# A change to a kernel

A Trainium2 kernel in raw Bass. Each change is traced through the code before it is run; then its result is given, and at the end why.

## The inputs

From the reference program:

~~~python
D_MODEL = 1024
BATCH = 1
SEQ = 1024
DEPTH = 1
DEC_BATCH = 8
DEC_SEQ = 1
PAST_LEN = 8192
PAGE_SIZE = 128
D_MIX = D_MODEL
C_A = D_MIX // 2
C_B = D_MIX - C_A
HEAD_A = 64
H_A = C_A // HEAD_A
LORA_DECAY = 32
LORA_AAA = 32
LORA_GATE = 96
N_SHIFT = 3 * C_A + LORA_DECAY + LORA_AAA + LORA_GATE
N_IN = N_SHIFT + 2 * C_B
SPLIT_A = (C_A, 2 * C_A, 3 * C_A, 3 * C_A + LORA_DECAY, 3 * C_A + LORA_DECAY + LORA_AAA)
CONV_W = 4
LRU_BLOCKS = 8
LRU_BW = C_B // LRU_BLOCKS
LRU_C = 8.0
N_GROUPS = 4
EXP_PER_GROUP = 4
N_EXPERTS = N_GROUPS * EXP_PER_GROUP
TOP_K = 2
D_EXPERT = 256
ALPHA = (2 * DEPTH) ** 0.25
BETA = (8 * DEPTH) ** -0.25
LN_EPS = 1e-5
GN_EPS = 64e-5
kernel_name = "hymba_rwkv7_rglru_hmoe_deepnorm_step"
~~~

The reference program's inputs, by name, type and shape:

~~~text
x_prompt: float32 [1, 1024, 1024]
x_sample: float32 [8, 1, 1024]
c_prompt: float32 [1, 1024]
c_sample: float32 [8, 1024]
state_wkv: float32 [1, 8, 8, 64, 64]
state_shift: float32 [1, 8, 1024]
state_conv: float32 [1, 8, 3, 512]
state_lru: float32 [1, 8, 512]
w_ada: float32 [1, 1024, 6144]
b_ada: float32 [1, 6144]
w_in: float32 [1, 1024, 2720]
mu_shift: float32 [1, 1696]
w0: float32 [1, 512]
w_decay_up: float32 [1, 32, 512]
a0: float32 [1, 512]
w_a_up: float32 [1, 32, 512]
w_g_up: float32 [1, 96, 512]
k_k: float32 [1, 512]
k_a: float32 [1, 512]
r_k: float32 [1, 8, 64]
lnx_gain: float32 [1, 512]
lnx_bias: float32 [1, 512]
conv_w: float32 [1, 4, 512]
conv_b: float32 [1, 512]
w_rgate: float32 [1, 8, 64, 64]
b_rgate: float32 [1, 512]
w_igate: float32 [1, 8, 64, 64]
b_igate: float32 [1, 512]
lru_lambda: float32 [1, 512]
w_out: float32 [1, 1024, 1024]
ln1_gain: float32 [1, 1024]
ln1_bias: float32 [1, 1024]
w_router_group: float32 [1, 1024, 4]
b_router_group: float32 [1, 4]
w_router_expert: float32 [1, 1024, 16]
b_router_expert: float32 [1, 16]
w_exp_gate: float32 [1, 16, 1024, 256]
w_exp_up: float32 [1, 16, 1024, 256]
w_exp_down: float32 [1, 16, 256, 1024]
ln2_gain: float32 [1, 1024]
ln2_bias: float32 [1, 1024]
~~~

## The kernel

This version passes the check below. Parts that the changes do not touch are left out, as marked.

~~~python
from contextlib import ExitStack
import numpy as np
import concourse.bass as bass
from concourse import mybir
ALU = mybir.AluOpType
ACT = mybir.ActivationFunctionType
F32 = mybir.dt.float32
I32 = mybir.dt.int32
U32 = mybir.dt.uint32
AX_X = mybir.AxisListType.X
P = 128
D_MODEL = 1024
KC = D_MODEL // P
SEQ = 1024
DEC = 8
NTOK = SEQ + DEC
NCOL = NTOK + DEC
NJ = 4
HEAD = 64
CHUNK = 64
HALF = 512
GRP = 256
PAD = 3
NEXP = 16
DEXP = 256
ALPHA = 2 ** 0.25
DECAY = float(np.exp(-0.5))
LN_EPS = 1e-5
GN_EPS = 64e-5
COLS = [(0, 348), (348, 348), (696, 344)]
STEPS = 32
TILES = [(i * P, P) for i in range(SEQ // P)] + [(SEQ, DEC)]
(MU_R, MU_K, MU_V, W0, A0, K_K, K_A, R_K, LNX_G, LNX_B, CW0, CW1, CW2, CW3, C_BIAS, B_RG, B_IG,
 LAM) = range(18)
NPRM = 18
ARENA = 53000
class Signal:
    def __init__(self, ctx, nc, name):
        self.sem = ctx.enter_context(nc.semaphore(name))
        self.n = 0
    def on(self, ins, k=1):
        ins.then_inc(self.sem, k)
        self.n += k
def build(nc, x_all, c_t, shift_t, wkv0, conv0, lru0, state_conv, w_ada, b_ada, w_in, w_lo, prm, mu_lo,
          w_wa_up, w_g_up, w_rg, w_ig, w_out, ln_rows, w_rt, b_rt, w_gu, w_dn,
          y_all, wkvp_o, wkvs_o, shift_o, conv_o, convs_o, lru_o):
    q_scr = nc.dram_tensor("q_scr", (6, 32, P), F32, kind="Internal").ap()
    y_scr = nc.dram_tensor("y_scr", (32, P), F32, kind="Internal").ap()
    h2_scr = nc.dram_tensor("h2_scr", (NTOK, D_MODEL), F32, kind="Internal").ap()
    slot_scr = nc.dram_tensor("slot_scr", (STEPS * P, D_MODEL), F32, kind="Internal").ap()
    with ExitStack() as ctx:
        def sb(name, shape, stack=ctx):
            return stack.enter_context(nc.sbuf_tensor(name, shape, F32))
        def sem(name):
            return ctx.enter_context(nc.semaphore(name))
        ps = ctx.enter_context(nc.psum_tensor("ps", [P, 8, 512], F32))
        arena = ctx.enter_context(nc.sbuf_tensor("arena", [P, ARENA], F32))
        at = [0]
        def take(n):
            at[0] += n
            assert at[0] <= ARENA
            return arena[:, at[0] - n:at[0]]
        def v3(ap, a):
            return ap.rearrange("p (a b) -> p a b", a=a)
        hT = v3(take(KC * NCOL), KC)
        yT_at = at[0]
        yT = v3(take(KC * NTOK), KC)
        modT = v3(take(48 * 9), 48)
        ident = take(P)
# ... lines 70 to 76 left out
        before = take(P)
# ... lines 78 to 86 left out
        bada = take(48)
        eps = take(2)
        S = v3(take(2 * P), 2)
# ... lines 90 to 92 left out
        mv = take(2)
        sd = take(1)
        rs = take(1)
# ... lines 96 to 99 left out
        ld_const = sem("ld_const")
        ld_cs = sem("ld_cs")
        ld_prev = sem("ld_prev")
        ld_samp = sem("ld_samp")
        ld_ada = [sem(f"ld_ada{i}") for i in range(2)]
        ld_x = [sem(f"ld_x{i}") for i in range(3)]
        ld_win = [sem(f"ld_win{i}") for i in range(3)]
        ld_lo = sem("ld_lo")
        consts_ready = sem("consts_ready")
        silu_ready = sem("silu_ready")
        cond_tanh = sem("cond_tanh")
        mod_mm = sem("mod_mm")
        mod_out = sem("mod_out")
        var_ready = sem("var_ready")
        sd_ready = sem("sd_ready")
        xn_ready = sem("xn_ready")
        xn_turned = sem("xn_turned")
        ht_dve = sem("ht_dve")
        ht_act = sem("ht_act")
        params_ready = sem("params_ready")
        lam_ln = sem("lam_ln")
        win_mm = sem("win_mm")
# ... lines 122 to 126 left out
        def names(*ns):
            return {n: sem(n) for n in ns}
# ... lines 129 to 140 left out
        SAMP = {}
# ... lines 142 to 189 left out
        chain_a = Signal(ctx, nc, "chain_a")
        chain_p = Signal(ctx, nc, "chain_p")
# ... lines 192 to 194 left out
        win = v3(take(3 * KC * P), 3)
        wa_up = take(512)[0:64]
        g_up = take(512)[0:96]
        rg = v3(take(NJ * P), NJ)
        ig = v3(take(NJ * P), NJ)
        reset = take(HALF)
        work = take(16 * HALF)
        (tmp, lam, cum, eP, eN, aa, kk, k2, bb, AR0, AR1, Bh, Kh, rkp, gg, Y) = (
            work[:, i * HALF:(i + 1) * HALF] for i in range(16))
        AR = work[:, 9 * HALF:11 * HALF].rearrange("p (w t) -> p w t", w=2)
        GB = 5888
        grpb = take(2 * GB)
# ... lines 207 to 213 left out
                def take(n):
                    nonlocal o
                    o += n
                    return grpb[:, o - n:o]
# ... lines 218 to 232 left out
                self.vtok = self.vb[:, 0:256].rearrange("p (a t) -> p a t", a=2)
                self.btok = self.vb[:, 256:512].rearrange("p (a t) -> p a t", a=2)
                self.kflat = take(256)
                self.ktok = self.kflat.rearrange("p (a t) -> p a t", a=2)
                self.rh = self.p_flat[:, 0:256]
            def bank(self, i):
                return ps[:, self.b + i, :]
        grp = [Grp(0), Grp(1)]
        ada = [grpb[:, 2048 * i:2048 * (i + 1)].rearrange("p (k m) -> p k m", k=KC) for i in range(2)]
        xr = [work[:, D_MODEL * i:D_MODEL * (i + 1)] for i in range(3)]
        xn = [work[:, D_MODEL * (3 + i):D_MODEL * (4 + i)] for i in range(2)]
        cs = work[:, 5 * D_MODEL:5 * D_MODEL + 72].rearrange("p (k b) -> p k b", k=KC)
        csg = work[:, 5 * D_MODEL + 72:5 * D_MODEL + 144].rearrange("p (k b) -> p k b", k=KC)
        SN = NJ * DEC
        sq_ = [grpb[:, 4096 + SN * i:4096 + SN * (i + 1)].rearrange("p (j b) -> p j b", j=NJ) for i in range(24)]
        (s_lam, s_a, s_kk, s_t, s_t1, s_g, s_bon, s_y, s_xc, s_tr, s_ti, s_t2, s_hs, s_gl, s_mu) = sq_[:15]
        s_vecs = grpb[:, 5120:5120 + 6 * SN].rearrange("p (q j b) -> p q j b", q=6, j=NJ)
        s_vflat = grpb[:, 5120:5120 + 6 * SN]
        s_qt = grpb[0:32, 5400:5400 + 6 * P]
        s_row = grpb[:, 6200:6200 + 5 * HEAD].rearrange("p (q k) -> p q k", q=5)
# ... lines 253 to 306 left out
        V, A, T, G = nc.vector, nc.scalar, nc.tensor, nc.gpsimd
        HV = {**h, **g_, **samp}
        ROWS2 = (16, 32, 24, 40)
        def pcol(q, j):
            return par[:, q, j:j + 1]
        D_W0, D_A0, D_OKA, D_RG, D_IG, D_ML, D_NML, D_TMP = range(8)
        def dcol(q, j):
            return der[:, q, j:j + 1]
        @block.sync
        def _(sp):
            sp.dma_start(cs, c_t).then_inc(ld_cs, 16)
            for dst, src in ((par, prm), (mu_wa, mu_lo[0:64]), (mu_gd, mu_lo[64:160]), (bada, b_ada),
                             (wa_up, w_wa_up), (g_up, w_g_up)):
                sp.dma_start(dst, src).then_inc(ld_const, 16)
            sp.wait_ge(consts_ready, 1)
            for n in range(2):
                for dst, src in ((rg, w_rg), (ig, w_ig)):
                    r0 = slice(64 * n, 64 * n + 64)
                    sp.dma_start(dst[r0, :, r0], src[:, r0, :].rearrange("j c d -> c j d")).then_inc(ld_const, 16)
            sp.dma_start(hT[:, :, NTOK:NCOL], shift_t).then_inc(ld_prev, 16)
            for i in range(3):
                sp.dma_start(xr[i], x_all[P * i:P * i + P, :]).then_inc(ld_x[i], 16)
            for n in range(24):
                if n >= 2:
                    sp.wait_ge(mod_mm, n - 1)
                sp.dma_start(ada[n % 2].rearrange("p k m -> p (k m)"), w_ada[n]).then_inc(ld_ada[n % 2], 16)
            for i, (r0, rt) in enumerate(TILES[3:]):
                sp.wait_ge(xn_ready, i + 1)
                sp.dma_start(xr[i % 3][0:rt], x_all[r0:r0 + rt, :]).then_inc(ld_x[i % 3], 16)
            sp.wait_ge(mod_mm, 24)
            sp.dma_start(wlo.rearrange("p k m -> p (k m)"), w_lo).then_inc(ld_lo, 16)
            for n in range(5 * NJ):
                if n >= 3:
                    sp.wait_ge(win_mm, 3 * (n - 3 + 2) + 3)
                sp.dma_start(win[:, n % 3, :], w_in[n]).then_inc(ld_win[n % 3], 16)
            for i, (r0, rt) in enumerate(TILES):
                sp.wait_ge(h2_ready, i + 1)
                sp.dma_start(h2_scr[r0:r0 + rt, :], n2[0:rt, i % 2, :]).then_inc(h2_stored[i % 2], 16)
            def load_expert(s, b, gu_used=None, dn_used=None):
                ex = sp.value_load(texp[0:1, bass.ds(s, 1)], min_val=0, max_val=NEXP - 1)
                if gu_used is not None:
                    sp.wait_ge(gu_mm, gu_used)
                sp.dma_start(exgu[b].rearrange("p k f -> p (k f)"),
                             w_gu[bass.ds(ex, 1)].rearrange("a p n -> (a p) n")).then_inc(ld_gu[b], 16)
                if dn_used is not None:
                    sp.wait_ge(dn_mm, dn_used)
                sp.dma_start(exdn[b].rearrange("p c d -> p (c d)"),
                             w_dn[bass.ds(ex, 1)].rearrange("a p n -> (a p) n")).then_inc(ld_dn[b], 16)
            sp.wait_ge(route_ready, 1)
            load_expert(0, 0)
            load_expert(1, 1)
            with sp.Fori(1, STEPS // 2) as i:
                for b in range(2):
                    load_expert(2 * i + b, b, 2 * i + (b - 1), 2 * i + (b - 1))
        @block.gpsimd
        def _(pool):
            def link(ins):
                chain_p.on(ins)
                pool.wait_ge(chain_p.sem, chain_p.n)
            def select(t, pattern, op, base, cm):
                link(G.affine_select(out=t, in_=t, compare_op=op, fill=0.0, base=base, pattern=pattern,
                                     channel_multiplier=cm))
            def same_block(t, size):
                v = t.rearrange("p (n c) -> p n c", c=size)
                select(v, [[-size, P // size], [0, size]], ALU.is_ge, 0, 1)
                select(v, [[size, P // size], [0, size]], ALU.is_ge, size - 1, -1)
            def later_block(t, size):
                v = t.rearrange("p (n c) -> p n c", c=size)
                select(v, [[-size, P // size], [0, size]], ALU.is_ge, -size, 1)
            for t in (rg, ig):
                link(G.memset(t, 0.0))
            link(G.memset(ones, 1.0))
            for t in (ident, blk_ones, mask_dt[:, 0], mask_dt[:, 1], mask_ak[:, 0], mask_d, mask_e, before, valid):
                link(G.memset(t, 1.0))
            link(G.memset(eps[:, 0:1], LN_EPS))
            link(G.memset(eps[:, 1:2], GN_EPS))
            link(G.memset(reset, 1.0))
            link(G.memset(reset.rearrange("p (c t) -> p c t", t=CHUNK)[:, :, 0:1], 0.0))
            for t in (pk, pr, pv, prec, pwa, pgd):
                link(G.memset(t[:, 0:PAD], 0.0))
            select(ident, [[-1, P]], ALU.is_equal, 0, 1)
            same_block(blk_ones, HEAD)
            same_block(mask_dt[:, 0], 16)
            select(mask_dt[:, 0], [[1, P]], ALU.is_gt, 0, -1)
            same_block(mask_dt[:, 1], CHUNK)
# ... lines 392 to 405 left out
            select(tok_id[:, 8:9], [[1, 1]], ALU.is_ge, DEC - 1, -1)
            G.tensor_scalar(blk_mean, blk_ones, 1.0 / HEAD, None, ALU.mult).then_inc(consts_ready, 1)
            pool.wait_ge(ht_dve, 9)
            pool.wait_ge(ht_act, 8)
            pool.dma_start(shift_o, hT[:, :, SEQ - 1:NTOK]).then_inc(outs, 16)
            pool.dma_start(convs_o, state_conv[:, 1:3, :]).then_inc(outs, 16)
            for j in range(NJ):
                pool.wait_ge(win_out, 6 + 15 * j + 12)
                pool.dma_start(conv_o[j], prec[:, PAD + SEQ - 3:PAD + NTOK]).then_inc(outs, 16)
            pool.wait_ge(HV["half_done"], 2 * NJ)
            pool.wait_ge(HV["y_out"], 16)
            pool.dma_start(s_Sf, wkv0).then_inc(ld_samp, 16)
            pool.dma_start(s_conv, conv0).then_inc(ld_samp, 16)
            pool.dma_start(s_lru0, lru0).then_inc(ld_samp, 16)
            pool.wait_ge(*SAMP["s_vrow"])
            pool.dma_start(q_scr.rearrange("q r c -> r q c"), s_qt.rearrange("r (q c) -> r q c", q=6)).then_inc(HV["s_stored"], 16)
            pool.wait_ge(HV["s_stored"], 16)
            flat = q_scr.rearrange("q r c -> q (r c)")
            for n, q in enumerate((0, 1, 2, 4, 5)):
                src = flat[q].rearrange("(r k) -> r k", k=HEAD).unsqueeze(1).to_broadcast([64, 2, HEAD])
                pool.dma_start(s_row[:, n, :], src).then_inc(HV["s_rows"], 16)
            pool.dma_start(s_vr, flat[3].rearrange("(r k) -> r k", k=32)).then_inc(HV["s_rows"], 16)
            pool.wait_ge(*SAMP["s_y"])
# ... lines 429 to 442 left out
            def modulate(i):
                rt = TILES[i][1]
                src = rowb if i < 8 else rows_s
                pool.wait_ge(n2_ready, i + 1)
                link(G.tensor_tensor(n2[0:rt, i % 2, :], n2[0:rt, i % 2, :], src[0:rt, 1, :], ALU.mult))
                G.tensor_tensor(n2[0:rt, i % 2, :], n2[0:rt, i % 2, :], src[0:rt, 2, :], ALU.add).then_inc(h2_ready, 1)
            for i, (r0, rt) in enumerate(TILES):
                if i >= 2:
                    pool.wait_ge(var_ready, 9 + 2 * (i - 2) + 1)
                pool.dma_start(xr2[0:rt, i % 2, :], x_all[r0:r0 + rt, :]).then_inc(ld_x2[i % 2], 16)
                if i:
                    modulate(i - 1)
# ... lines 455 to 458 left out
            def gather(s, b):
                pool.indirect_dma_start(xg[:, b, :], None, h2_scr,
                                        bass.IndirectOffsetOnAxis(perm[:, s:s + 1], 0)).then_inc(ld_xg[b], 16)
# ... lines 462 to 469 left out
                    pool.wait_ge(yg_used, i - 1)
                for a in range(2):
                    pool.indirect_dma_start(yg[i % 2][0:rt, a, :], None, slot_scr,
                                            bass.IndirectOffsetOnAxis(posu[0:rt, a, i:i + 1], 0)).then_inc(ld_yg[i % 2], 16)
            pool.wait_ge(outs, 16 * 9)
        @block.tensor
        def _(pe):
            bank = [ps[:, i, :] for i in range(8)]
            pe.wait_ge(silu_ready, 1)
            for n in range(24):
                pe.wait_ge(ld_ada[n % 2], 16 * (n // 2 + 1))
                if n >= 2:
                    pe.wait_ge(mod_out, n - 1)
                for m in range(2):
                    for k in range(KC):
                        mm = T.matmul(ps[:, n % 2, 16 * m:16 * m + 9], ada[n % 2][:, k, P * m:P * m + P],
                                      csg[:, k, :], start=(k == 0), stop=(k == KC - 1))
                mm.then_inc(mod_mm, 1)
            pe.wait_ge(consts_ready, 1)
            for i, (r0, rt) in enumerate(TILES):
                pe.wait_ge(xn_ready, i + 1)
                if i >= 2:
                    pe.wait_ge(ht_dve, i - 1)
                    pe.wait_ge(ht_act, i - 1)
                for k in range(KC):
                    tr_ = T.transpose(ps[:, 2 + 2 * (i % 2) + k // 4, P * (k % 4):P * (k % 4) + rt],
                                      xn[i % 2][0:rt, P * k:P * k + P], ident[0:rt, 0:rt])
                tr_.then_inc(xn_turned, 1)
            pe.wait_ge(ht_dve, 9)
            pe.wait_ge(ht_act, 8)
            pe.wait_ge(ld_prev, 16)
            def project(n, lhs, rows):
                for c, (c0, w) in enumerate(COLS):
                    if n:
                        pe.wait_ge(win_out, 3 * (n - 1) + c + 1)
                    for k in range(KC):
                        mm = T.matmul(ps[0:rows, c, 0:w], lhs(k), hT[:, k, c0:c0 + w],
                                      start=(k == 0), stop=(k == KC - 1))
                    mm.then_inc(win_mm, 1)
            pe.wait_ge(ld_lo, 16)
            project(0, lambda k: wlo[:, k, 0:64], 64)
            project(1, lambda k: wlo[:, k, 64:160], 96)
            pe.wait_ge(ld_const, 16 * 10)
            for j in range(NJ):
                if j:
                    pe.wait_ge(HV["half_done"], 2 * j)
                for q in range(5):
                    n = 5 * j + q
                    pe.wait_ge(ld_win[n % 3], 16 * (n // 3 + 1))
                    project(n + 2, lambda k: win[:, n % 3, P * k:P * k + P], P)
                for hf in range(2):
                    it = 2 * j + hf
# ... lines 522 to 534 left out
                    T.matmul(bank[0], rg[:, j, :], xc, start=True, stop=True)
                    T.matmul(bank[1], ig[:, j, :], xc, start=True, stop=True).then_inc(HV["gate_mm"], 1)
                    pe.wait_ge(HV["rkp_ready"], it + 1)
                    T.matmul(bank[7], blk_ones, rkp, start=True, stop=True).then_inc(HV["bonus_mm"], 1)
                    pe.wait_ge(HV["prep_done"], it + 1)
                    pe.wait_ge(HV["bonus_out"], it + 1)
                    def heads():
                        for hh in range(2):
                            for a in range(2):
                                yield hh, a, slice(HEAD * hh, HEAD * hh + HEAD)
                    def stage(g, name, waits, products):
                        gi = 2 * it + g
                        for w in waits:
                            pe.wait_ge(HV[w], gi + 1)
                        for out, lhs, rhs in products:
                            mm = T.matmul(out, lhs, rhs, start=True, stop=True)
                        mm.then_inc(HV[name], 1)
                    def unit(g, b):
                        return grp[g].bank(b).rearrange("p (h a t) -> p h a t", h=2, a=2)
                    def zunit(g, b):
                        return grp[g].bank(b).rearrange("p (w a h t) -> p w a h t", w=2, a=2, h=2)
                    def toks(g, a):
                        return slice(grp[g].c0 + P * a, grp[g].c0 + P * a + P)
# ... lines 558 to 569 left out
                    for g in range(2):
                        q = grp[g]
                        pe.wait_ge(HV["ak_out"], 2 * it + g + 1)
                        for a in range(2):
                            for b_, o, src in ((2, 0, AR0[:, toks(g, a)]), (2, 256, Kh[:, toks(g, a)]),
                                               (3, 0, pv[:, t0 + q.c0 + P * a:t0 + q.c0 + P * a + P]),
                                               (3, 256, Bh[:, toks(g, a)])):
                                mm = T.transpose(q.bank(b_)[:, o + P * a:o + P * a + P], src, ident)
                        mm.then_inc(HV["turned"], 1)
                    for g in range(2):
                        q = grp[g]
# ... lines 581 to 686 left out
            for k in range(4 * KC):
# ... lines 688 to 691 left out
                T.transpose(bank[5 + k % 2][0:DEC, P:2 * P], modT[:, ROWS2[k // 8] + k % 8, 1:9],
                            ident).then_inc(row_mm, 1)
            pe.wait_ge(ld_wout, 16 * KC)
            pe.wait_ge(*SAMP["s_done"])
            def turn_h2(i):
# ... lines 697 to 700 left out
                for k in range(KC):
                    mm = T.transpose(ps[:, 4 + k // 4, P * (k % 4):P * (k % 4) + rt],
                                     n2[0:rt, i % 2, P * k:P * k + P], ident[0:rt, 0:rt])
                mm.then_inc(h2_turned, 1)
                pe.wait_ge(h2t_out, i + 1)
                for k in range(KC):
                    mm = T.matmul(ps[0:rt, 6, 20 * i:20 * i + 20], h2t[:, k, 0:rt], wrt[:, k, :],
                                  start=(k == 0), stop=(k == KC - 1))
                mm.then_inc(router_mm, 1)
            pe.wait_ge(ld_late, 16 * 6)
            pe.wait_ge(row_out, 4 * KC)
            for i, (r0, rt) in enumerate(TILES):
                for n in range(2):
                    if i >= 2:
                        pe.wait_ge(wo_out, i - 1)
                    for k in range(KC):
                        mm = T.matmul(ps[0:rt, 2 * (i % 2) + n, :], yT[:, k, r0:r0 + rt],
                                      wout[:, k, 512 * n:512 * n + 512], start=(k == 0), stop=(k == KC - 1))
                    mm.then_inc(wo_mm, 1)
                if i:
                    turn_h2(i - 1)
# ... lines 722 to 730 left out
            def turn_rows(s, b):
                for k in range(KC):
                    mm = T.transpose(ps[:, k // 4, P * (k % 4):P * (k % 4) + P], xg[:, b, P * k:P * k + P], ident)
                mm.then_inc(xg_turned, 1)
            def gate_up(s, b):
                for k in range(KC):
                    mm = T.matmul(ps[:, 2 + b, :], xgt[b][:, k, :], exgu[b][:, k, :], start=(k == 0), stop=(k == KC - 1))
                mm.then_inc(gu_mm, 1)
            def turn_hidden(s, b):
                for c in range(2):
                    mm = T.transpose(ps[:, 4 + b, P * c:P * c + P], hid[:, b, P * c:P * c + P], ident)
                mm.then_inc(hid_turned, 1)
            def down(s, b):
                for n in range(2):
                    for c in range(2):
                        mm = T.matmul(ps[:, 6 + n, :], hidt[b][:, c, :], exdn[b][:, c, 512 * n:512 * n + 512],
                                      start=(c == 0), stop=(c == 1))
                mm.then_inc(dn_mm, 1)
            pe.wait_ge(route_ready, 1)
            pe.wait_ge(ld_xg[0], 16)
# ... lines 751 to 780 left out
            pe.wait_ge(ld_dn[1], 16 * (STEPS // 2))
            down(STEPS, 1)
        @block.scalar
        def _(act):
            def link(ins):
                chain_a.on(ins)
                act.wait_ge(chain_a.sem, chain_a.n)
            act.wait_ge(ld_cs, 16)
            A.activation(csg, cs, ACT.Tanh, scale=0.5).then_inc(cond_tanh, 1)
            act.wait_ge(ld_const, 16 * 10)
            link(A.activation(der[:, D_TMP, :], par[:, LAM, :], ACT.Abs))
            link(A.activation(der[:, D_TMP, :], der[:, D_TMP, :], ACT.Exp, scale=-1.0))
            A.activation(der[:, D_TMP, :], der[:, D_TMP, :], ACT.Ln, bias=ones[:, 0:1]).then_inc(lam_ln, 1)
            for i, (r0, rt) in enumerate(TILES):
                act.wait_ge(var_ready, i + 1)
                if i >= 1:
                    act.wait_ge(xn_ready, i)
                A.activation(sd[0:rt], mv[0:rt, 1:2], ACT.Sqrt, bias=eps[0:rt, 0:1]).then_inc(sd_ready, 1)
                if i < 8:
                    if i == 0:
                        act.wait_ge(mod_out, 8)
                    act.wait_ge(xn_turned, i + 1)
                    for k in range(4, 8):
                        last = A.activation(hT[:, k, r0:r0 + rt], ps[:, 3 + 2 * (i % 2), P * (k - 4):P * (k - 3)],
                                            ACT.Identity, bias=modT[:, k, 0:1], scale=modT[:, 8 + k, 0:1])
                    last.then_inc(ht_act, 1)
            def project_out(n, dst):
                for c, (c0, w) in enumerate(COLS):
                    act.wait_ge(win_mm, 3 * n + c + 1)
                    A.activation(dst[:, PAD + c0:PAD + c0 + w], ps[0:dst.shape[0], c, 0:w], ACT.Copy).then_inc(win_out, 1)
            project_out(0, pwa)
            project_out(1, pgd)
            act.wait_ge(lora_shifted, 1)
            A.activation(pwa[0:32, PAD:PAD + NTOK], pwa[0:32, PAD:PAD + NTOK], ACT.Tanh).then_inc(lora_tanh, 1)
            A.activation(pgd[:, PAD:PAD + NTOK], pgd[:, PAD:PAD + NTOK], ACT.Tanh, scale=0.5).then_inc(lora_tanh, 1)
            act.wait_ge(params_ready, 1)
            for j in range(NJ):
                if j:
                    act.wait_ge(HV["half_done"], 2 * j)
                for q, dst in enumerate((pk, pr, pv, prec, pgate)):
# ... lines 821 to 823 left out
                for hf in range(2):
# ... lines 825 to 830 left out
                    A.activation(lam, ps[:, 3, :], ACT.Tanh, scale=0.5, bias=dcol(D_W0, j))
                    A.activation(aa, ps[:, 4, :], ACT.Tanh, scale=0.5, bias=dcol(D_A0, j)).then_inc(HV["ta_ready"], 1)
                    A.activation(gg, ps[:, 5, :], ACT.Copy).then_inc(HV["g_ready"], 1)
                    act.wait_ge(HV["shifted"], j + 1)
# ... lines 835 to 838 left out
                    link(A.activation(tr, ps[:, 0, :], ACT.Tanh, scale=0.5, bias=dcol(D_RG, j)))
                    A.activation(ti, ps[:, 1, :], ACT.Tanh, scale=0.5, bias=dcol(D_IG, j)).then_inc(HV["gates_tanh"], 1)
                    link(A.activation(t2, tr, ACT.Tanh, scale=dcol(D_ML, j), bias=dcol(D_ML, j)))
                    A.activation(tr, tr, ACT.Exp, scale=dcol(D_NML, j), bias=dcol(D_NML, j)).then_inc(HV["lru_exp"], 1)
                    act.wait_ge(HV["cum_ready"], it + 1)
                    A.activation(eP, cum, ACT.Exp)
# ... lines 845 to 848 left out
                    A.activation(pgate[:, cols], pgate[:, cols], ACT.Gelu_apprx_tanh).then_inc(HV["gelu_ready"], 1)
                    def out(g, name, wait, dst, src):
                        act.wait_ge(HV[wait], 2 * it + g + 1)
                        A.activation(dst, src, ACT.Copy).then_inc(HV[name], 1)
                    def two(g, b):
                        return ps[:, 4 * g + b:4 * g + b + 2, :].rearrange("p b x -> p (b x)")
# ... lines 855 to 879 left out
                    act.wait_ge(HV["var_mm"], it + 1)
                    A.activation(eP, ps[:, 1, :], ACT.Sqrt, bias=eps[:, 1:2]).then_inc(HV["gsd_ready"], 1)
            def tile_act(dst, src, f, scale, bias):
                for j in range(NJ):
                    s_ = dcol(scale, j) if isinstance(scale, int) else scale
                    last = A.activation(dst[:, j, :], src(j), f, scale=s_, bias=dcol(bias, j))
                return last
            def pcols(b_):
                return lambda j: ps[:, b_, DEC * j:DEC * j + DEC]
# ... lines 889 to 906 left out
            act.wait_ge(*SAMP["s_var"])
            A.activation(s_t1.rearrange("p j b -> p (j b)"), ps[:, 4, 0:SN], ACT.Sqrt, bias=eps[:, 1:2]).then_inc(SAMP["s_gsd"][0], 1)
            def h2t_copy(i):
                rt = TILES[i][1]
                act.wait_ge(h2_turned, i + 1)
                if i:
                    act.wait_ge(router_mm, i)
                for n in range(2):
                    last = A.activation(h2t[:, 4 * n:4 * n + 4, 0:rt],
                                        ps[:, 4 + n, :].rearrange("p (k t) -> p k t", k=4)[:, :, 0:rt], ACT.Copy)
                last.then_inc(h2t_out, 1)
            for i, (r0, rt) in enumerate(TILES):
                act.wait_ge(var_ready, 9 + 2 * i + 1)
                A.activation(sd[0:rt], mv[0:rt, 1:2], ACT.Sqrt, bias=eps[0:rt, 0:1]).then_inc(sd_ready, 1)
                act.wait_ge(var_ready, 9 + 2 * i + 2)
                A.activation(sd[0:rt], mv[0:rt, 1:2], ACT.Sqrt, bias=eps[0:rt, 0:1]).then_inc(sd_ready, 1)
                if i:
                    h2t_copy(i - 1)
# ... lines 925 to 930 left out
            def rows_copy(s, b):
                act.wait_ge(xg_turned, s + 1)
                A.activation(xgt[b].rearrange("p k t -> p (k t)"), ps[:, 0:2, :].rearrange("p b x -> p (b x)"),
                             ACT.Copy).then_inc(xgt_out, 1)
            def hidden(s, b):
                act.wait_ge(gu_mm, s + 1)
                A.activation(sil, ps[:, 2 + b, 0:DEXP], ACT.Silu).then_inc(silu_out, 1)
            def hidden_copy(s, b):
                act.wait_ge(hid_turned, s + 1)
                A.activation(hidt[b].rearrange("p c t -> p (c t)"), ps[:, 4 + b, 0:DEXP], ACT.Copy).then_inc(hidt_out, 1)
            def store(s, b):
                act.wait_ge(ys_out, s + 1)
                act.dma_start(slot_scr.rearrange("(s p) d -> s p d", p=P)[bass.ds(s, 1)].rearrange("s p d -> (s p) d"),
                              ys[:, b, :]).then_inc(slot_stored[b], 16)
# ... lines 945 to 948 left out
            def act_step(s, b, more):
                hidden(s, b)
                if more:
                    rows_copy(s + 1, 1 - b)
                hidden_copy(s, b)
                store(s - 1, 1 - b)
# ... lines 955 to 961 left out
            for i, (r0, rt) in enumerate(TILES):
                act.wait_ge(var_ready, 27 + i + 1)
                A.activation(sd[0:rt], mv[0:rt, 1:2], ACT.Sqrt, bias=eps[0:rt, 0:1]).then_inc(sd_ready, 1)
                act.wait_ge(y_ready, i + 1)
                act.dma_start(y_all[r0:r0 + rt, :], fz[0:rt, i % 2, :]).then_inc(y_stored[i % 2], 16)
            act.wait_ge(y_stored[0], 16 * 5)
            act.wait_ge(y_stored[1], 16 * 4)
        @block.vector
        def _(dve):
            def link(ins):
                chain_v.on(ins)
                dve.wait_ge(chain_v.sem, chain_v.n)
            def done(ins, s_, n):
                ins.then_inc(s_, 1)
                dve.wait_ge(s_, n)
            TT, TS, STT = V.tensor_tensor, V.tensor_scalar, V.scalar_tensor_tensor
            dve.wait_ge(cond_tanh, 1)
            link(STT(out=csg, in0=csg, scalar=1.0, in1=cs, op0=ALU.add, op1=ALU.mult))
            done(TS(csg, csg, 0.5, None, ALU.mult), silu_ready, 1)
            dve.wait_ge(ld_const, 16 * 10)
            dve.wait_ge(consts_ready, 1)
            link(TS(bada[:, 8:24], bada[:, 8:24], 1.0, None, ALU.add))
            link(TS(bada[:, 32:48], bada[:, 32:48], 1.0, None, ALU.add))
            for d_, q_, m_ in ((D_W0, W0, 0.5), (D_A0, A0, 0.5), (D_RG, B_RG, 0.5), (D_IG, B_IG, 0.5)):
                link(TS(der[:, d_, :], par[:, q_, :], m_, None, ALU.mult))
            link(TS(der[:, D_OKA, :], par[:, K_A, :], -1.0, 1.0, ALU.mult, ALU.add))
            dve.wait_ge(lam_ln, 1)
            link(TS(der[:, D_ML, :], par[:, LAM, :], -1.0, 0.0, ALU.mult, ALU.max))
            link(TT(der[:, D_ML, :], der[:, D_ML, :], der[:, D_TMP, :], ALU.add))
            link(TS(der[:, D_ML, :], der[:, D_ML, :], 4.0, None, ALU.mult))
            done(TS(der[:, D_NML, :], der[:, D_ML, :], -1.0, None, ALU.mult), params_ready, 1)
            def moments(src, rt, s_, n):
                link(V.bn_stats(st[0:rt, 0, :], src[:, 0:512]))
                link(V.bn_stats(st[0:rt, 1, :], src[:, 512:1024]))
                done(V.bn_aggr(mv[0:rt], st[0:rt]), s_, n)
            def mod_rows(n):
                dve.wait_ge(mod_mm, n + 1)
                src = ps[:, n % 2, 0:32].rearrange("p (m b) -> p m b", m=2)[:, :, 0:9]
                TT(modT[:, 2 * n:2 * n + 2, :], src, bada[:, 2 * n:2 * n + 2].unsqueeze(2).to_broadcast([P, 2, 9]),
                   ALU.add).then_inc(mod_out, 1)
            for n in range(24):
                mod_rows(n)
            dve.wait_ge(mod_out, 24)
            def ht_tile(i):
                r0, rt = TILES[i]
                dve.wait_ge(xn_turned, i + 1)
                if i < 8:
                    for k in range(4):
                        last = TS(hT[:, k, r0:r0 + rt], ps[:, 2 + 2 * (i % 2), P * k:P * k + P],
                                  modT[:, 8 + k, 0:1], modT[:, k, 0:1], ALU.mult, ALU.add)
                else:
                    for b_ in range(2):
                        src = ps[:, 2 + 2 * (i % 2) + b_, :].rearrange("p (k t) -> p k t", k=4)[:, :, 0:DEC]
                        dst = hT[:, 4 * b_:4 * b_ + 4, SEQ:NTOK]
                        link(TT(dst, src, modT[:, 8 + 4 * b_:12 + 4 * b_, 1:9], ALU.mult))
                        last = TT(dst, dst, modT[:, 4 * b_:4 * b_ + 4, 1:9], ALU.add)
                last.then_inc(ht_dve, 1)
            for i, (r0, rt) in enumerate(TILES):
                dve.wait_ge(ld_x[i % 3], 16 * (i // 3 + 1))
                x_ = xr[i % 3][0:rt]
                moments(x_, rt, var_ready, i + 1)
                dve.wait_ge(sd_ready, i + 1)
                link(V.reciprocal(rs[0:rt], sd[0:rt]))
                if i >= 2:
                    dve.wait_ge(xn_turned, i - 1)
                done(TS(xn[i % 2][0:rt], x_, mv[0:rt, 0:1], rs[0:rt], ALU.subtract, ALU.mult), xn_ready, i + 1)
                if i:
                    ht_tile(i - 1)
            ht_tile(8)
            def shift(b_, o, n, mu, rows=P):
                link(TT(tmp[0:rows, 0:n], b_[:, o - 1:o - 1 + n], b_[:, o:o + n], ALU.subtract))
                return STT(out=b_[:, o:o + n], in0=tmp[0:rows, 0:n], scalar=mu, in1=b_[:, o:o + n],
                           op0=ALU.mult, op1=ALU.add)
            S0, S1 = PAD + SEQ, PAD + NTOK
            dve.wait_ge(win_out, 6)
            for b_, mu, rows in ((pwa, mu_wa, 64), (pgd, mu_gd, 96)):
                link(shift(b_, PAD + HALF, HALF, mu, rows))
                link(shift(b_, PAD, HALF, mu, rows))
                link(TT(tmp[0:rows, 0:DEC], b_[:, S1:S1 + DEC], b_[:, S0:S1], ALU.subtract))
                link(STT(out=b_[:, S0:S1], in0=tmp[0:rows, 0:DEC], scalar=mu, in1=b_[:, S0:S1], op0=ALU.mult,
                         op1=ALU.add))
            V.memset(rs, 0.0).then_inc(lora_shifted, 1)
            dve.wait_ge(lora_tanh, 2)
            done(TS(pgd[:, PAD:S1], pgd[:, PAD:S1], 0.5, 0.5, ALU.mult, ALU.add), lora_ready, 1)
# ... lines 1046 to 1105 left out
                    def banks2(g, b_, w):
                        return ps[:, 4 * g + b_:4 * g + b_ + 2, 0:w]
                    def four(m):
                        return m.unsqueeze(1).to_broadcast([P, 4, P])
                    def v4(ap):
                        return ap.rearrange("p h a t -> p (h a) t")
# ... lines 1112 to 1174 left out
                    link(TT(Y, Y, eP, ALU.mult))
                    link(TS(Y, Y, pcol(LNX_G, j), pcol(LNX_B, j), ALU.mult, ALU.add))
                    link(TT(Y, Y, rkp, ALU.add))
                    dve.wait_ge(HV["g_ready"], n1)
                    if hf:
                        link(V.tensor_copy(sfin[:, j, :], S[:, 0, :]))
                    done(TT(yT[:, j, HALF * hf:HALF * hf + HALF], Y, gg, ALU.mult), HV["half_done"], n1)
            def pb(q):
                return par[:, q, :].unsqueeze(2).to_broadcast([P, NJ, DEC])
            dve.wait_ge(ld_samp, 16 * 3)
            link(TT(s_xc, s_conv[:, :, 0, :], pb(CW0), ALU.mult))
            for m in (1, 2, 3):
                link(TT(s_kk, s_conv[:, :, m, :] if m < 3 else pxs, pb(CW0 + m), ALU.mult))
                link(TT(s_xc, s_xc, s_kk, ALU.add))
            done(TT(s_xc, s_xc, pb(C_BIAS), ALU.add), *SAMP["s_conv"])
            k_, r_, v_ = psm[:, 0], psm[:, 1], psm[:, 2]
            link(TT(s_kk, k_, pb(K_K), ALU.mult))
            done(TT(s_t, s_kk, s_kk, ALU.mult), *SAMP["s_sq"])
            dve.wait_ge(*SAMP["s_wa"])
# ... lines 1194 to 1228 left out
            def krow(n):
                return s_row[:, n, :].unsqueeze(1).to_broadcast([P, 32, HEAD])
            def vrow(x_):
                return x_.unsqueeze(2).to_broadcast([P, 32, HEAD])
            link(TT(s_T, s_S, krow(3), ALU.mult))
# ... lines 1234 to 1253 left out
            def rows_out(k):
                dve.wait_ge(row_mm, k + 1)
                c_ = slice(P * (k % 8), P * (k % 8) + P)
                V.tensor_copy(rowb[:, k // 8, c_], ps[:, 5 + k % 2, 0:P])
                V.tensor_copy(rows_s[0:DEC, k // 8, c_], ps[0:DEC, 5 + k % 2, P:2 * P]).then_inc(row_out, 1)
            for k in range(4 * KC):
                if k >= 8:
# ... lines 1261 to 1266 left out
            dve.wait_ge(row_out, 4 * KC)
            def norm(dst, src, rt, s_sd, n):
                dve.wait_ge(s_sd, n)
                link(V.reciprocal(rs[0:rt], sd[0:rt]))
                return TS(dst, src, mv[0:rt, 0:1], rs[0:rt], ALU.subtract, ALU.mult)
# ... lines 1272 to 1294 left out
            def b4(x_):
                return x_.unsqueeze(2).to_broadcast([P, 9, 4])
            def first_of_max(o_, eq, left):
                link(V.memset(left, 1.0))
                for m in range(4):
                    link(TT(o_[:, :, m], eq[:, :, m], left, ALU.mult))
                    link(TT(left, left, o_[:, :, m], ALU.subtract))
# ... lines 1302 to 1375 left out
            def dve_hid(s, b):
                dve.wait_ge(silu_out, s + 1)
                V.tensor_tensor(hid[:, b, :], sil, ps[:, 2 + b, DEXP:2 * DEXP], ALU.mult).then_inc(hid_out, 1)
            def dve_ys(s, i, b, first):
                dve.wait_ge(dn_mm, s + 1)
                if not first:
                    dve.wait_ge(slot_stored[b], 16 * i)
                V.tensor_copy(ys[:, b, :], ps[:, 6:8, :].rearrange("p b x -> p (b x)")).then_inc(ys_out, 1)
# ... lines 1384 to 1412 left out
def kernel(x_prompt, x_sample, c_prompt, c_sample, state_wkv, state_shift, state_conv, state_lru,
# ... lines 1414 to 1419 left out
    def tiles(v):
        return np.asarray(v).reshape(-1, P).T
    def rows(w):
        w = np.asarray(w)
        return w.reshape(KC, P, -1).transpose(1, 0, 2)
# ... lines 1425 to 1466 left out
    for name, a in d.items():
        a = np.ascontiguousarray(a)
        arrays[f"in_{name}"] = a
        args[name] = nc.dram_tensor(f"in_{name}", a.shape, mybir.dt.from_np(a.dtype), kind="ExternalInput").ap()
    for name, shape in outs.items():
        args[name] = nc.dram_tensor(f"out_{name}", shape, F32, kind="ExternalOutput").ap()
# ... lines 1473 to 1487 left out
~~~

## The check

Each version is built for the chip and then run in the instruction-level simulator with its race detector on. The run must end, and the outputs must be finite and agree with the reference within bounds. A version can fail by a data race, a semaphore race, a deadlock, NaN or inf, wrong values, a read of memory that it has not written, or a refusal by the build. The simulator fills memory that was never written with NaN and refuses most reads of bytes that still belong to an earlier tile.

## Change 1, to the kernel above

~~~diff
--- before.py
+++ after.py
@@ -28,6 +28,7 @@
 LN_EPS = 1e-5
 GN_EPS = 64e-5
 COLS = [(0, 348), (348, 348), (696, 344)]
+MOD0 = 8
 STEPS = 32
 TILES = [(i * P, P) for i in range(SEQ // P)] + [(SEQ, DEC)]
 (MU_R, MU_K, MU_V, W0, A0, K_K, K_A, R_K, LNX_G, LNX_B, CW0, CW1, CW2, CW3, C_BIAS, B_RG, B_IG,
@@ -239,8 +240,8 @@
                 return ps[:, self.b + i, :]
         grp = [Grp(0), Grp(1)]
         ada = [grpb[:, 2048 * i:2048 * (i + 1)].rearrange("p (k m) -> p k m", k=KC) for i in range(2)]
-        xr = [work[:, D_MODEL * i:D_MODEL * (i + 1)] for i in range(3)]
-        xn = [work[:, D_MODEL * (3 + i):D_MODEL * (4 + i)] for i in range(2)]
+        xn = ([work[:, D_MODEL * i:D_MODEL * (i + 1)] for i in range(5)] +
+              [grpb[:, GB + D_MODEL * i:GB + D_MODEL * (i + 1)] for i in range(4)])
         cs = work[:, 5 * D_MODEL:5 * D_MODEL + 72].rearrange("p (k b) -> p k b", k=KC)
         csg = work[:, 5 * D_MODEL + 72:5 * D_MODEL + 144].rearrange("p (k b) -> p k b", k=KC)
         SN = NJ * DEC
@@ -318,26 +319,30 @@
             for dst, src in ((par, prm), (mu_wa, mu_lo[0:64]), (mu_gd, mu_lo[64:160]), (bada, b_ada),
                              (wa_up, w_wa_up), (g_up, w_g_up)):
                 sp.dma_start(dst, src).then_inc(ld_const, 16)
-            sp.wait_ge(consts_ready, 1)
-            for n in range(2):
-                for dst, src in ((rg, w_rg), (ig, w_ig)):
-                    r0 = slice(64 * n, 64 * n + 64)
-                    sp.dma_start(dst[r0, :, r0], src[:, r0, :].rearrange("j c d -> c j d")).then_inc(ld_const, 16)
-            sp.dma_start(hT[:, :, NTOK:NCOL], shift_t).then_inc(ld_prev, 16)
-            for i in range(3):
-                sp.dma_start(xr[i], x_all[P * i:P * i + P, :]).then_inc(ld_x[i], 16)
-            for n in range(24):
+            def load_rows(g):
+                for i in range(3 * g, 3 * g + 3):
+                    r0, rt = TILES[i]
+                    sp.dma_start(xn[i][0:rt], x_all[r0:r0 + rt, :]).then_inc(ld_x[g], 16)
+            def load_mod(n):
                 if n >= 2:
                     sp.wait_ge(mod_mm, n - 1)
                 sp.dma_start(ada[n % 2].rearrange("p k m -> p (k m)"), w_ada[n]).then_inc(ld_ada[n % 2], 16)
-            for i, (r0, rt) in enumerate(TILES[3:]):
-                sp.wait_ge(xn_ready, i + 1)
-                sp.dma_start(xr[i % 3][0:rt], x_all[r0:r0 + rt, :]).then_inc(ld_x[i % 3], 16)
-            sp.wait_ge(mod_mm, 24)
+            load_rows(0)
+            load_mod(0)
+            load_mod(1)
+            load_rows(1)
+            load_rows(2)
+            for n in range(2, MOD0):
+                load_mod(n)
             sp.dma_start(wlo.rearrange("p k m -> p (k m)"), w_lo).then_inc(ld_lo, 16)
-            for n in range(5 * NJ):
-                if n >= 3:
-                    sp.wait_ge(win_mm, 3 * (n - 3 + 2) + 3)
+            sp.dma_start(hT[:, :, NTOK:NCOL], shift_t).then_inc(ld_prev, 16)
+            for n in range(3):
+                sp.dma_start(win[:, n % 3, :], w_in[n]).then_inc(ld_win[n % 3], 16)
+                load_mod(MOD0 + n)
+            for n in range(MOD0 + 3, 24):
+                load_mod(n)
+            for n in range(3, 5 * NJ):
+                sp.wait_ge(win_mm, 3 * (n - 3 + 2) + 3)
                 sp.dma_start(win[:, n % 3, :], w_in[n]).then_inc(ld_win[n % 3], 16)
             for i, (r0, rt) in enumerate(TILES):
                 sp.wait_ge(h2_ready, i + 1)
@@ -375,11 +380,15 @@
                 select(v, [[-size, P // size], [0, size]], ALU.is_ge, -size, 1)
             for t in (rg, ig):
                 link(G.memset(t, 0.0))
+            for n in range(2):
+                for dst, src in ((rg, w_rg), (ig, w_ig)):
+                    r0 = slice(64 * n, 64 * n + 64)
+                    pool.dma_start(dst[r0, :, r0], src[:, r0, :].rearrange("j c d -> c j d")).then_inc(ld_samp, 16)
             link(G.memset(ones, 1.0))
+            link(G.memset(eps[:, 1:2], GN_EPS))
+            G.memset(eps[:, 0:1], LN_EPS).then_inc(consts_ready, 1)
             for t in (ident, blk_ones, mask_dt[:, 0], mask_dt[:, 1], mask_ak[:, 0], mask_d, mask_e, before, valid):
                 link(G.memset(t, 1.0))
-            link(G.memset(eps[:, 0:1], LN_EPS))
-            link(G.memset(eps[:, 1:2], GN_EPS))
             link(G.memset(reset, 1.0))
             link(G.memset(reset.rearrange("p (c t) -> p c t", t=CHUNK)[:, :, 0:1], 0.0))
             for t in (pk, pr, pv, prec, pwa, pgd):
@@ -476,24 +485,25 @@
         def _(pe):
             bank = [ps[:, i, :] for i in range(8)]
             pe.wait_ge(silu_ready, 1)
-            for n in range(24):
+            def mod_mms(n, bank_):
                 pe.wait_ge(ld_ada[n % 2], 16 * (n // 2 + 1))
-                if n >= 2:
-                    pe.wait_ge(mod_out, n - 1)
                 for m in range(2):
                     for k in range(KC):
-                        mm = T.matmul(ps[:, n % 2, 16 * m:16 * m + 9], ada[n % 2][:, k, P * m:P * m + P],
+                        mm = T.matmul(ps[:, bank_, 16 * m:16 * m + 9], ada[n % 2][:, k, P * m:P * m + P],
                                       csg[:, k, :], start=(k == 0), stop=(k == KC - 1))
                 mm.then_inc(mod_mm, 1)
-            pe.wait_ge(consts_ready, 1)
+            for n in range(MOD0):
+                mod_mms(n, n)
+            pe.wait_ge(consts_ready, 2)
+            pe.wait_ge(mod_out, MOD0)
             for i, (r0, rt) in enumerate(TILES):
                 pe.wait_ge(xn_ready, i + 1)
-                if i >= 2:
-                    pe.wait_ge(ht_dve, i - 1)
-                    pe.wait_ge(ht_act, i - 1)
+                if i >= 4:
+                    pe.wait_ge(ht_dve, i - 3)
+                    pe.wait_ge(ht_act, i - 3)
                 for k in range(KC):
-                    tr_ = T.transpose(ps[:, 2 + 2 * (i % 2) + k // 4, P * (k % 4):P * (k % 4) + rt],
-                                      xn[i % 2][0:rt, P * k:P * k + P], ident[0:rt, 0:rt])
+                    tr_ = T.transpose(ps[:, 2 * (i % 4) + k // 4, P * (k % 4):P * (k % 4) + rt],
+                                      xn[i][0:rt, P * k:P * k + P], ident[0:rt, 0:rt])
                 tr_.then_inc(xn_turned, 1)
             pe.wait_ge(ht_dve, 9)
             pe.wait_ge(ht_act, 8)
@@ -506,10 +516,16 @@
                         mm = T.matmul(ps[0:rows, c, 0:w], lhs(k), hT[:, k, c0:c0 + w],
                                       start=(k == 0), stop=(k == KC - 1))
                     mm.then_inc(win_mm, 1)
+                    m = MOD0 + 3 * n + c
+                    if m < 24:
+                        if m >= MOD0 + 2:
+                            pe.wait_ge(mod_out, m - 1)
+                        mod_mms(m, 3 + m % 2)
             pe.wait_ge(ld_lo, 16)
             project(0, lambda k: wlo[:, k, 0:64], 64)
             project(1, lambda k: wlo[:, k, 64:160], 96)
-            pe.wait_ge(ld_const, 16 * 10)
+            pe.wait_ge(ld_const, 16 * 6)
+            pe.wait_ge(ld_samp, 16 * 4)
             for j in range(NJ):
                 if j:
                     pe.wait_ge(HV["half_done"], 2 * j)
@@ -787,27 +803,35 @@
                 act.wait_ge(chain_a.sem, chain_a.n)
             act.wait_ge(ld_cs, 16)
             A.activation(csg, cs, ACT.Tanh, scale=0.5).then_inc(cond_tanh, 1)
-            act.wait_ge(ld_const, 16 * 10)
+            act.wait_ge(ld_const, 16 * 6)
             link(A.activation(der[:, D_TMP, :], par[:, LAM, :], ACT.Abs))
             link(A.activation(der[:, D_TMP, :], der[:, D_TMP, :], ACT.Exp, scale=-1.0))
+            act.wait_ge(consts_ready, 1)
             A.activation(der[:, D_TMP, :], der[:, D_TMP, :], ACT.Ln, bias=ones[:, 0:1]).then_inc(lam_ln, 1)
             for i, (r0, rt) in enumerate(TILES):
                 act.wait_ge(var_ready, i + 1)
                 if i >= 1:
                     act.wait_ge(xn_ready, i)
                 A.activation(sd[0:rt], mv[0:rt, 1:2], ACT.Sqrt, bias=eps[0:rt, 0:1]).then_inc(sd_ready, 1)
+            act.wait_ge(mod_out, MOD0)
+            for i, (r0, rt) in enumerate(TILES):
                 if i < 8:
-                    if i == 0:
-                        act.wait_ge(mod_out, 8)
                     act.wait_ge(xn_turned, i + 1)
                     for k in range(4, 8):
-                        last = A.activation(hT[:, k, r0:r0 + rt], ps[:, 3 + 2 * (i % 2), P * (k - 4):P * (k - 3)],
+                        last = A.activation(hT[:, k, r0:r0 + rt], ps[:, 1 + 2 * (i % 4), P * (k - 4):P * (k - 3)],
                                             ACT.Identity, bias=modT[:, k, 0:1], scale=modT[:, 8 + k, 0:1])
                     last.then_inc(ht_act, 1)
             def project_out(n, dst):
                 for c, (c0, w) in enumerate(COLS):
                     act.wait_ge(win_mm, 3 * n + c + 1)
                     A.activation(dst[:, PAD + c0:PAD + c0 + w], ps[0:dst.shape[0], c, 0:w], ACT.Copy).then_inc(win_out, 1)
+                    m = MOD0 + 3 * n + c
+                    if m < 24:
+                        act.wait_ge(mod_mm, m + 1)
+                        for a in range(2):
+                            last = A.activation(modT[:, 2 * m + a, :], ps[:, 3 + m % 2, 16 * a:16 * a + 9],
+                                                ACT.Identity, bias=bada[:, 2 * m + a:2 * m + a + 1])
+                        last.then_inc(mod_out, 1)
             project_out(0, pwa)
             project_out(1, pgd)
             act.wait_ge(lora_shifted, 1)
@@ -978,7 +1002,7 @@
             dve.wait_ge(cond_tanh, 1)
             link(STT(out=csg, in0=csg, scalar=1.0, in1=cs, op0=ALU.add, op1=ALU.mult))
             done(TS(csg, csg, 0.5, None, ALU.mult), silu_ready, 1)
-            dve.wait_ge(ld_const, 16 * 10)
+            dve.wait_ge(ld_const, 16 * 6)
             dve.wait_ge(consts_ready, 1)
             link(TS(bada[:, 8:24], bada[:, 8:24], 1.0, None, ALU.add))
             link(TS(bada[:, 32:48], bada[:, 32:48], 1.0, None, ALU.add))
@@ -996,38 +1020,35 @@
                 done(V.bn_aggr(mv[0:rt], st[0:rt]), s_, n)
             def mod_rows(n):
                 dve.wait_ge(mod_mm, n + 1)
-                src = ps[:, n % 2, 0:32].rearrange("p (m b) -> p m b", m=2)[:, :, 0:9]
+                src = ps[:, n, 0:32].rearrange("p (m b) -> p m b", m=2)[:, :, 0:9]
                 TT(modT[:, 2 * n:2 * n + 2, :], src, bada[:, 2 * n:2 * n + 2].unsqueeze(2).to_broadcast([P, 2, 9]),
                    ALU.add).then_inc(mod_out, 1)
-            for n in range(24):
-                mod_rows(n)
-            dve.wait_ge(mod_out, 24)
             def ht_tile(i):
                 r0, rt = TILES[i]
                 dve.wait_ge(xn_turned, i + 1)
                 if i < 8:
                     for k in range(4):
-                        last = TS(hT[:, k, r0:r0 + rt], ps[:, 2 + 2 * (i % 2), P * k:P * k + P],
+                        last = TS(hT[:, k, r0:r0 + rt], ps[:, 2 * (i % 4), P * k:P * k + P],
                                   modT[:, 8 + k, 0:1], modT[:, k, 0:1], ALU.mult, ALU.add)
                 else:
                     for b_ in range(2):
-                        src = ps[:, 2 + 2 * (i % 2) + b_, :].rearrange("p (k t) -> p k t", k=4)[:, :, 0:DEC]
+                        src = ps[:, 2 * (i % 4) + b_, :].rearrange("p (k t) -> p k t", k=4)[:, :, 0:DEC]
                         dst = hT[:, 4 * b_:4 * b_ + 4, SEQ:NTOK]
                         link(TT(dst, src, modT[:, 8 + 4 * b_:12 + 4 * b_, 1:9], ALU.mult))
                         last = TT(dst, dst, modT[:, 4 * b_:4 * b_ + 4, 1:9], ALU.add)
                 last.then_inc(ht_dve, 1)
             for i, (r0, rt) in enumerate(TILES):
-                dve.wait_ge(ld_x[i % 3], 16 * (i // 3 + 1))
-                x_ = xr[i % 3][0:rt]
+                dve.wait_ge(ld_x[i // 3], 16 * 3)
+                x_ = xn[i][0:rt]
                 moments(x_, rt, var_ready, i + 1)
                 dve.wait_ge(sd_ready, i + 1)
                 link(V.reciprocal(rs[0:rt], sd[0:rt]))
-                if i >= 2:
-                    dve.wait_ge(xn_turned, i - 1)
-                done(TS(xn[i % 2][0:rt], x_, mv[0:rt, 0:1], rs[0:rt], ALU.subtract, ALU.mult), xn_ready, i + 1)
-                if i:
-                    ht_tile(i - 1)
-            ht_tile(8)
+                done(TS(x_, x_, mv[0:rt, 0:1], rs[0:rt], ALU.subtract, ALU.mult), xn_ready, i + 1)
+            for n in range(MOD0):
+                mod_rows(n)
+            dve.wait_ge(mod_out, MOD0)
+            for i in range(9):
+                ht_tile(i)
             def shift(b_, o, n, mu, rows=P):
                 link(TT(tmp[0:rows, 0:n], b_[:, o - 1:o - 1 + n], b_[:, o:o + n], ALU.subtract))
                 return STT(out=b_[:, o:o + n], in0=tmp[0:rows, 0:n], scalar=mu, in1=b_[:, o:o + n],
@@ -1181,7 +1202,7 @@
                     done(TT(yT[:, j, HALF * hf:HALF * hf + HALF], Y, gg, ALU.mult), HV["half_done"], n1)
             def pb(q):
                 return par[:, q, :].unsqueeze(2).to_broadcast([P, NJ, DEC])
-            dve.wait_ge(ld_samp, 16 * 3)
+            dve.wait_ge(ld_samp, 16 * 7)
             link(TT(s_xc, s_conv[:, :, 0, :], pb(CW0), ALU.mult))
             for m in (1, 2, 3):
                 link(TT(s_kk, s_conv[:, :, m, :] if m < 3 else pxs, pb(CW0 + m), ALU.mult))
~~~

### Trace

1. The hunks in order.
- MOD0 = 8 is added.
- `xr` goes; `xn` becomes nine row buffers, five in `work` and four in `grpb` from GB.
- SP: new load order. The waits `consts_ready, 1` and `mod_mm, 24` go, and the `rg`/`ig` loads leave.
- Pool: loads `rg`/`ig` on `ld_samp`; `consts_ready` is raised early, then again at the end.
- PE: modulation 0..7 in banks 0..7, transposes in four bank pairs, modulation 8..23 inside `project` in banks 3/4.
- ACT: `ld_const` 96, split norm loop, drains modulation 8..23 into `modT`.
- DVE: `ld_const` 96, in-place normalisation, then eight `mod_rows`, then all `ht_tile`s, and `ld_samp` 112.

2. Buffer extents. `work` is 8192 columns. `xn[0..4]` covers 0..5120, `cs` 5120..5192, `csg` 5192..5264. `grpb` is 11776 columns; `ada` covers 0..4096, and `xn[5..8]` covers 5888..9984. There are nine buffers for nine tiles, so no slot is reused, and none overlaps `ada` or `csg`.

3. Row loads. Each `ld_x[g]` receives three DMAs, 48 in all. DVE waits `ld_x[i // 3], 16 * 3`, the full count, so the Trainium skill's warning about partial counts from DMAs sharing a semaphore does not bite. `ld_const` now has exactly six DMAs, and all waiters ask for 96.

4. `rg`/`ig` on Pool. Both memsets are linked, and Pool waits on chain_p before `pool.dma_start(dst[r0, :, r0], ...)`. Four DMAs give 64. Could the later three `ld_samp` DMAs help meet PE's 64? They are issued after `half_done, 2 * NJ`, which depends on PE having passed that wait. The DVE wait becomes 64 + 48 = 112. The destination slices have partition in dim 0 and 64 contiguous elements last, with no cast. Further `ld_samp` waits in omitted lines, if any, are not visible.

5. `consts_ready`. Value 1 follows `ones` and `eps[:, 1:2]` (linked) and comes from the `eps[:, 0:1]` memset itself. ACT waits 1 before `Ln` with `bias=ones`; its Sqrt with `eps` comes later. Value 2 comes from the final `blk_mean` instruction, behind the linked selects. PE waits 2 before it uses `ident`. DVE waits only 1, so who orders its later reads of masks, pads and `reset`? `ht_tile(0)` waits `xn_turned, 1`, which PE raises after `consts_ready, 2`. ACT gets the same edge through `xn_turned`. Both are ordered before `pwa` is touched.

6. Norm loop. Tile 0: DVE raises var_ready 1, ACT raises sd_ready 1, and DVE writes `x_` in place and raises xn_ready 1. Tile 4: ACT waits var_ready 5 and xn_ready 4 before overwriting `sd`; DVE's reciprocal of tile 3 is done by then. `mv` is rewritten only after the DVE waited on xn_ready. Tile 8 uses 8 rows in both. The in-place operation has exactly equal input and output patterns, not a shifted overlap. ACT's first loop no longer waits on PE, so there is no cycle.

7. Modulation 0..7. PE writes bank n; DVE reads `ps[:, n, 0:32]` after mod_mm n+1, while PE is already in a later bank. SP's load_mod(7) waits mod_mm 6, meaning modulations 0..5 are done and slot 1 is free. `modT` 0..15 is filled, exactly the shift rows 0..7 and scale rows 8..15 that `ht_tile` and ACT read. PE waits `mod_out, MOD0` before transposes reuse any bank.

8. Transposes. Tile i takes banks 2*(i%4) and the next. Tile 4 waits ht_dve 1 and ht_act 1, which is tile 0 drained from banks 0/1. Tile 8 waits 5 and 5, so tile 4 is drained on both engines, and then DVE alone reads banks 0 and 1 while ACT may read banks 3, 5 or 7. Every concurrent pair is in a different bank. `project(0)` waits 9 and 8.

9. Modulation 8..23. m = 8 + 3n + c: n=0 gives 8, 9, 10; n=3 gives 17..19; n=5, c=0 gives 23. Banks are 3 for even and 4 for odd; projections use 0..2. m=10 waits mod_out 9, so m=8 has left bank 3. m=23 waits 22, so 21 has left bank 4. ACT waits mod_mm m+1, then writes two 9-wide rows with a `[P, 1]` bias from `bada`; the +1 additions to `bada` precede DVE's `mod_rows`, which ACT waited for. The omitted ACT j-loop lines must call `project_out` with n+2, as its form suggests.

10. Two engines raise `mod_out`. Could ACT's increments satisfy a wait meant for DVE's eight? ACT's first needs PE's m=8, which follows ht_dve 9, and DVE reaches that only after its own `mod_out, 8` wait. PE's and ACT's waits for 8 likewise precede it. Later waits count ACT increments only, in order.

11. SP against PE for deadlock. The last modulation load waits mod_mm 22, that is modulations 0..21; m=21 is n=4, c=1. `project(4)` uses `win` index 2, loaded before load_mod(10). Index 3 is needed first by `project(5)`; it is issued after load_mod(23), with win_mm 9 already reachable. ACT's stop at `lora_shifted` needs win_out 6, raised in `project_out(1)`, and m=13 drains right after. No cycle forms.

12. Reuse of banks 3/4 by the half stage. PE's `project(6)`, c=1 waits win_out 17. ACT issues the drain of m=23 between win_out 16 and 17, and ScalarE is strict FIFO, so banks 3 and 4 are drained before the LoRA products.

13. Lifetime of `csg` and `ada`. PE reads `csg` until m=23, and `csg` lies in AR1. The lora shifts write `tmp`, columns 0..512, whose `xn[0]` was turned long before. The exponentials `eP` come after ACT's j=0 projections. DVE's lines after lora_ready are left out, but products with `eP` cannot precede the end of m=23. `Grp` buffers in `grpb` are likewise stages after the projections on the PE side.

14. `wlo` load. The removed `mod_mm, 24` wait stood before it; now it follows a wait for mod_mm 6, and `ada` loads continue. Does `wlo` share bytes with `ada` or `xn`? Its definition is left out, so this remains open. Its 1280 columns could have space of their own. `win` does have its own `take`.

15. Readers of `modT` beyond row 15. The row transposes read up to 47 on PE, long after win_out 17, which ACT raised behind its last `modT` write. Step 9's values reach them.

16. Weighing: every printed chain closes. The riskiest new access is the pair of modulation banks 3/4 inside `project`, closed by `pe.wait_ge(mod_out, m - 1)` and by the win_out 17 wait. What is left is the unseen placement of `wlo`, whose failure would be a data race. The forecast is a pass.

Verdict before the run: it passes the check (chance of passing: 82 in 100).

### Result

The version passed the check.

## Why change 1 passed

A near version failed with a data race:

~~~text
RaceCondition: Single-core race (core 0)
READ(arena) without proper synchronization with prior op WRITE(arena) which is Pool instruction #11, but this READ is only synchronized with Pool instructions through #4.
Prior Instruction I-285 :  PL Memset out=[dt.float32@arena_set+17392:[[53000, 128], [1, 128]]] mode=Const constant=1065353216  update:S[chain_p]++1
Current Instruction I-4918 : ACT Activation wait:S[chain_a]>=2 out=[dt.float32@arena_set+18727:[[53000, 128], [1, 4]]] in=[dt.float32@arena_set+18727:[[53000, 128], [1, 4]], dt.float32@arena_set+17392:[[53000, 128], [1, 1]], 1, 0] func=ActivationFunctionType.Ln  update:S[lam_ln]++1
~~~

From that version to this one:

~~~diff
--- before.py
+++ after.py
@@ -807,4 +807,5 @@
             link(A.activation(der[:, D_TMP, :], par[:, LAM, :], ACT.Abs))
             link(A.activation(der[:, D_TMP, :], der[:, D_TMP, :], ACT.Exp, scale=-1.0))
+            act.wait_ge(consts_ready, 1)
             A.activation(der[:, D_TMP, :], der[:, D_TMP, :], ACT.Ln, bias=ones[:, 0:1]).then_inc(lam_ln, 1)
             for i, (r0, rt) in enumerate(TILES):
~~~

The easiest break is ACT's first use of Pool constants. In the passing kernel, `act.wait_ge(ld_const, 16 * 10)` covered it indirectly. SP issued the last four `ld_const` loads only after `sp.wait_ge(consts_ready, 1)`, so 160 implied that Pool had filled `ones` and `eps`. The change moves those four loads to Pool on `ld_samp` and lowers the wait to `16 * 6`. The six remaining loads wait for nothing from Pool, so 96 no longer says anything about `ones`.

The added `act.wait_ge(consts_ready, 1)` restores the edge. Pool links `G.memset(ones, 1.0)` and `eps[:, 1:2]`, and raises the semaphore on the `eps[:, 0:1]` memset. The same wait covers ACT's later Sqrt bias.

The near version lacks only that line, and its run names the pair. I-285 is the Pool memset of 1.0 (1065353216) at `arena_set+17392`. I-4918 is the ACT `Ln`, with a one-column operand at the same address and only `wait:S[chain_a]>=2`. ACT was ordered with Pool only through #4, and the memset is #11.

The deciding rule, that a write on one engine needs a semaphore chain to its reader on another, comes from the message and from the Trainium skill's architecture page, which says the engines run in parallel and synchronize only through semaphores.

On a chip. No chip run of this version is shown, and a pass in the simulator leaves that open.

The trace in hindsight. The forecast was right. Step 5 decided it: it placed "ACT waits 1 before `Ln` with `bias=ones`" against the linked memset, the very edge the near version lacks. It did not say that the old 160 count had carried this edge, but its reason stands. Step 14 left the place of `wlo` open; its definition is not printed, and the pass with the race detector on settles that doubt for the checker. Steps 9 and 13 also rested partly on left-out lines: the ACT j loop's `project_out` calls and DVE's first writes into AR1 and the `Grp` buffers. The pass settles those for the checker too.

To carry over. When DMAs leave a shared load semaphore and its wait counts are lowered, check what the dropped DMAs had waited for. Each reader that got another engine's constants through the old count needs its own wait before the first read, unless another semaphore chain already orders it.
